# A change to a kernel

A Trainium2 kernel in raw Bass. Each change is traced through the code before it is run; then its result is given, and at the end why.

## The inputs

From the reference program:

~~~python
D_MODEL = 1024
BATCH = 1
SEQ = 512
DEPTH = 2
DEC_BATCH = 1
DEC_SEQ = 64
PAST_LEN = 256
CHUNK = 64
N_MIXERS = 2
N_LAYERS_A = (DEPTH + 1) // 2
N_LAYERS_B = DEPTH // 2
HEAD_DIM = 64
N_HEADS_A = 16
N_KV_A = 4
GQA_REP = N_HEADS_A // N_KV_A
N_IDX_HEADS = 8
IDX_DIM = 64
IDX_ROPE_DIM = 32
TOPK_CAP = 256
N_HEADS_B = 16
D_FF = -(-8 * D_MODEL // (3 * 256)) * 256
ROPE_THETA = 10000.0
QBLOCK = 128
EPS = 1e-6
FORGET_BIAS_MEAN = 3.0
A_WIDTHS = (N_HEADS_A * HEAD_DIM, N_KV_A * HEAD_DIM, N_KV_A * HEAD_DIM, N_IDX_HEADS * IDX_DIM, IDX_DIM, N_IDX_HEADS)
A_IN = sum(A_WIDTHS)
B_INNER = N_HEADS_B * HEAD_DIM
B_WIDTHS = (B_INNER, B_INNER, B_INNER, B_INNER, N_HEADS_B)
B_IN = sum(B_WIDTHS)
kernel_name = "dsa_fox_streaming_encoder_step"
_drawn_inputs = setup_inputs
def setup_inputs(seed: int = 0) -> dict:
    key = jax.random.key(seed)
    ks = jax.random.split(key, 24)
    def nrm(k, shape, s):
        return jax.random.normal(k, shape, jnp.float32) * s
    d = D_MODEL
    return {
        "x_prompt": nrm(ks[0], (BATCH, SEQ, d), 1.0),
        "x_sample": nrm(ks[1], (DEC_BATCH, DEC_SEQ, d), 1.0),
        "cache_a_k": nrm(ks[2], (N_LAYERS_A, DEC_BATCH, PAST_LEN, N_KV_A, HEAD_DIM), 1.0),
        "cache_a_v": nrm(ks[3], (N_LAYERS_A, DEC_BATCH, PAST_LEN, N_KV_A, HEAD_DIM), 1.0),
        "cache_a_kidx": nrm(ks[4], (N_LAYERS_A, DEC_BATCH, PAST_LEN, IDX_DIM), 1.0),
        "cache_b_k": nrm(ks[5], (N_LAYERS_B, DEC_BATCH, PAST_LEN, N_HEADS_B, HEAD_DIM), 1.0),
        "cache_b_v": nrm(ks[6], (N_LAYERS_B, DEC_BATCH, PAST_LEN, N_HEADS_B, HEAD_DIM), 1.0),
        "cache_b_logf": jax.nn.log_sigmoid(FORGET_BIAS_MEAN + nrm(ks[7], (N_LAYERS_B, DEC_BATCH, PAST_LEN, N_HEADS_B), 1.0)),
        "c_prompt": nrm(ks[8], (BATCH, d), 1.0),
        "c_sample": nrm(ks[9], (DEC_BATCH, d), 1.0),
        "w_ada": nrm(ks[10], (DEPTH, d, 6 * d), 0.5 * d ** -0.5),
        "b_ada": nrm(ks[11], (DEPTH, 6 * d), 0.01),
        "g_mix": 1.0 + nrm(ks[12], (DEPTH, d), 0.02),
        "g_ffn": 1.0 + nrm(ks[13], (DEPTH, d), 0.02),
        "w_in_a": nrm(ks[14], (N_LAYERS_A, d, A_IN), d ** -0.5),
        "w_out_a": nrm(ks[15], (N_LAYERS_A, N_HEADS_A * HEAD_DIM, d), (N_HEADS_A * HEAD_DIM) ** -0.5),
        "w_in_b": nrm(ks[16], (N_LAYERS_B, d, B_IN), d ** -0.5),
        "b_forget": FORGET_BIAS_MEAN + nrm(ks[17], (N_LAYERS_B, N_HEADS_B), 0.1),
        "w_out_b": nrm(ks[18], (N_LAYERS_B, B_INNER, d), B_INNER ** -0.5),
        "w_ffn_in": nrm(ks[19], (DEPTH, d, 2 * D_FF), d ** -0.5),
        "w_ffn_out": nrm(ks[20], (DEPTH, D_FF, d), D_FF ** -0.5),
        "w_ada_final": nrm(ks[21], (d, 2 * d), 0.5 * d ** -0.5),
        "b_ada_final": nrm(ks[22], (2 * d,), 0.01),
        "g_final": 1.0 + nrm(ks[23], (d,), 0.02),
    }
def setup_inputs(seed=0):
    import zlib
    import numpy as np
    out = dict(_drawn_inputs(seed))
    spreads = {}
    factors = {'cache_b_k': 4.822,
     'cache_b_v': 3.725,
     'cache_b_logf': 8.0,
     'b_ada': 3.345,
     'g_mix': 2.806,
     'g_ffn': 7.159,
     'b_ada_final': 4.275,
     'g_final': 3.028}
    for name, (base, spread) in spreads.items():
        noise = np.random.default_rng([zlib.crc32(name.encode()), seed]).standard_normal(out[name].shape)
        drawn = base * np.exp(spread * noise) if base else spread * noise
        out[name] = __import__('jax').numpy.asarray(drawn.astype(out[name].dtype))
    for name, factor in factors.items():
        out[name] = (out[name] * factor).astype(out[name].dtype)
    return out
~~~

## The kernel

This version passes the check below. Parts that the changes do not touch are left out, as marked.

~~~python
from contextlib import ExitStack
import numpy as np
import concourse.bass as bass
from concourse import mybir
from concourse.alu_op_type import AluOpType as ALU
F32 = mybir.dt.float32
F32R = mybir.dt.float32r
BF16 = mybir.dt.bfloat16
ACT = mybir.ActivationFunctionType
ds = bass.ds
P = 128
D = 1024
NP_, NS = 512, 64
TOK = NP_ + NS
HALF = TOK // 2
# ... lines 16 to 19 left out
KT = D // P
NQT = NP_ // P
PAIRS = 8
# ... lines 23 to 44 left out
U_FG = U_F0B + KT
U_B = U_FG + 1
U_OB = U_B + 4 * PAIRS
# ... lines 48 to 54 left out
FIRST = (0, N_A, N_ALL, N_ALL + N_A, 2 * N_ALL)
# ... lines 56 to 118 left out
ACT_N0, ACT_N1, ACT_N2, ACT_OB, ACT_N3 = 0, KT, 3 * KT, 5 * KT, 6 * KT
# ... lines 120 to 129 left out
def host_constants():
# ... lines 131 to 135 left out
    for half in (32, 16):
# ... lines 137 to 140 left out
        for h in range(2):
            for d in range(2 * half):
                row = 64 * h + d
                first = d < half
# ... lines 145 to 149 left out
def encoder_step(nc, i, o):
    ctx = ExitStack()
    with ctx:
        def sem(name):
            return ctx.enter_context(nc.semaphore(name))
        def sb(name, shape, dt=F32, scope=ctx):
            return scope.enter_context(nc.sbuf_tensor(name, shape, dt))
        x = sb("x", [P, KT, TOK])
        act_hi = sb("act_hi", [P, KT, TOK], F32R)
        act_lo = sb("act_lo", [P, KT, TOK], F32R)
# ... lines 160 to 179 left out
        rinv = sb("rinv", [P, 4, 3])
# ... lines 181 to 234 left out
        qo = sb("qo", [P, PAIRS, TOK])
# ... lines 236 to 292 left out
        kS_b = sb("kS_b", [P, 2, NK], scope=b)
        vS_b = sb("vS_b", [P, 2, 7, P], scope=b)
        vTb_b = sb("vTb_b", [P, TOK], scope=b)
# ... lines 296 to 302 stand in the diff
        S = ctx.enter_context(nc.psum_tensor("S", [P, 2, 512], F32))
        T = ctx.enter_context(nc.psum_tensor("T", [P, 512], F32))
        O = ctx.enter_context(nc.psum_tensor("O", [P, 512], F32))
        y_bank = [T[:, :], O[:, :], lin[:, 0, 0, :], lin[:, 0, 1, :], lin[:, 1, 0, :], lin[:, 1, 1, :]]
# ... lines 307 to 317 left out
        lin_free = [sem("lin_free0"), sem("lin_free1")]
# ... lines 319 to 325 left out
        t_ready, t_free = sem("t_ready"), sem("t_free")
# ... lines 327 to 329 left out
        y_done, f_done, acthi_done, act_ready = sem("y_done"), sem("f_done"), sem("acthi_done"), sem("act_ready")
# ... lines 331 to 341 left out
        pv_done, o_free = sem("pv_done"), sem("o_free")
        o_copied = sem("o_copied")
        hidhi_done, hid_ready, silu_done = sem("hidhi_done"), sem("hid_ready"), sem("silu_done")
        z_done, lf_act, lf_dve = sem("z_done"), sem("lf_act"), sem("lf_dve")
        cum_out = sem("cum_out")
# ... lines 347 to 353 stand in the diff
        sp_done, x1_done, sv_step, sg_done, hf_done = (
            sem("sp_done"), sem("x1_done"), sem("sv_step"), sem("sg_done"), sem("hf_done"))
# ... lines 356 to 360 left out
        def lin_u(u, cut=HALF):
            return lin[:, u % 2, :, :].rearrange("p b c -> p (b c)")[:, 512 - cut:512 - cut + TOK]
        def half_tok(h):
            return slice(0, NB) if h == 0 else slice(NB, TOK)
# ... lines 365 to 387 left out
        def probs(pr, k, e):
            return pr[:, PR[k] + e * (k + 1) * P:PR[k] + (e + 1) * (k + 1) * P]
        def free_count(u):
            return u // 2 + 1
# ... lines 392 to 400 left out
        def _(sp):
# ... lines 402 to 409 left out
            def ada_load(n):
                sp.wait_ge(ada_used, max(n - 3, min(n - 1, KT)))
                if n == KT + 2:
                    sp.wait_ge(act_ready, ACT_N0 + KT)
# ... lines 414 to 430 left out
            def mid_load(r, kt, it=0, guard=None):
                if guard is not None:
                    sp.wait_ge(mid_acc, 4 * it + guard)
                sp.dma_start(ada_raw[:, r, :], i["w_ada"][1, ds(kt * P, P), MID:MID + 2 * D]).then_inc(mid_in[r], 16)
# ... lines 435 to 562 left out
            sp.wait_ge(act_ready, ACT_N2 + 2 * KT)
            sp.dma_start(lfc[:, :, :], i["cache_b_logf"][0, 0].rearrange("(t p) h -> p t h", p=P)).then_inc(lfc_in, 16)
            def kv_cache_load(par, pair, it=0, guard=True):
                if guard:
                    sp.wait_ge(pv_done, 8 * it + guard)
                cols = ds(pair * P, P)
# ... lines 569 to 591 left out
            mid_load(0, 0)
            mid_load(1, 1)
            for c in range(1, 4):
                w_load(U_B + 4 + c, wb[:, c * D + P:c * D + 2 * P], KT, P)
            with sp.Fori(0, PAIRS // 2 - 1) as it:
                for r in range(2):
                    pair = 2 * it + r + 2
                    for c in range(4):
                        w_load(U_B + 8 + 4 * r + c, wb[:, ds(pair * P + c * D, P)], KT, P, it, 8)
# ... lines 601 to 607 stand in the diff
                h, t = j % 2, j // 2
                sp.wait_ge(y_free[j % 2], j // 2 + 1)
                dst = o["y_p"][0, t * P:(t + 1) * P, :] if t < 4 else o["y_s"][0]
# ... lines 611 to 615 left out
        def _(pe):
            def lin_part(u, part, kt, m, hi, lo, it=0, per=0, ready=None, some=None, at=None):
                steps = [(p, t) for p in range(3) for t in range(kt)]
                if part is not None:
                    a, b = ((0, 6), (6, 9), (9, 12), (0, 4), (4, 8), (8, 12))[part]
                    steps = steps[a * kt // 4:b * kt // 4]
                if some is not None:
                    steps = some
                if steps[0] == (0, 0):
                    pe.wait_ge(whi_done, per * it + u + 1)
                    if u < 2:
                        for h in range(2):
                            pe.wait_ge(xt_free[h], 4 + (u == 0))
                    if u >= 2:
                        pe.wait_ge(lin_free[u % 2], (per // 2) * it + u // 2)
                for p, t in steps:
                    if (p, t) == (1, 0):
                        pe.wait_ge(wlo_sem(u), per * it + lo_count(u))
                    if ready is not None and p != 1:
                        have, base = ready[p // 2]
                        pe.wait_ge(have, base + t + 1)
                    w = (w_lo if p == 1 else w_hi)[:, u % 2, t * m:(t + 1) * m]
                    for h in range(2):
                        tok = slice(h * HALF, (h + 1) * HALF)
                        last = nc.tensor.matmul(lin_u(u)[0:m, tok], w, (lo if p == 2 else hi)[:, at(t) if at else t, tok],
                                                start=(p == 0 and t == 0), stop=(p == 2 and t == kt - 1))
                if steps[-1] == (2, kt - 1):
                    last.then_inc(mm_done, 1)
            def half_part(u, h, kt, m, hi, lo, steps, base=None, count=False):
                tok = half_tok(h)
                if steps[0] == (0, 0) and h == 0:
                    pe.wait_ge(whi_done, u + 1)
                    pe.wait_ge(lin_free[u % 2], u // 2)
                for p, t in steps:
                    if (p, t) == (1, 0) and h == 0:
                        pe.wait_ge(wlo_sem(u), lo_count(u))
                    if base is not None and p != 1:
                        pe.wait_ge(acthi_done if p == 0 else act_ready, base + KT * h + t + 1)
# ... lines 654 to 693 left out
            def split_ready(base):
                return (acthi_done, base), (act_ready, base)
# ... lines 696 to 1005 left out
            def out_stage(u0, kt, ready, hi, lo, collect, nz=None, rest=None, pairs=0, at=None):
                for m in range(KT if nz is None else KT - 2):
                    if pairs and m < 2:
                        pe.wait_ge(sv_step, step(pairs - 1, S_C21 if m else S_C12))
                    some = [(p, t) for p in range(3) for t in range(kt)]
                    if m == 0 and rest is not None:
                        some = rest
                    have = ready if m == 0 else None
                    if m - 1 in collect:
                        lin_part(u0 + m, None, kt, P, hi, lo, ready=have, some=some[:kt], at=at)
                        sum_transpose(collect[m - 1])
                        some = some[kt:]
# ... lines 1018 to 1023 left out
            def product(n, i):
                q = 7 * n + i
                first = n in FIRST
# ... lines 1027 to 1094 left out
            def k_tokens(half, par, kp, t, it=0, tper=0, per=0):
                t_use(t + half, it, tper)
                if half == 0:
                    pe.wait_ge(lin_free[kp % 2], (per // 2) * it + free_count(kp))
# ... lines 1099 to 1106 left out
            def v_tokens(half, vp, t, it=0, tper=0, per=0):
                if half == 0:
                    pe.wait_ge(lin_free[vp % 2], (per // 2) * it + free_count(vp))
# ... lines 1110 to 1125 left out
            s_unit(0, 0, 32, 0, 8, qS_b[:, 0, :], kS_b[:, 0, :],
                   [(lin_free[U_B % 2], free_count(U_B)), (t_free, T_B0 + 2)], True)
            linear(U_B + 3)
            v_tokens(0, U_B + 2, T_B0 + 3)
            v_tokens(1, U_B + 2, T_B0 + 3)
            def b_ready(u, par, rnd, it, per):
                return [(lin_free[u % 2], (per // 2) * it + free_count(u)),
# ... lines 1133 to 1140 stand in the diff
                    for k in range(4):
                        n = 32 + 4 * r + k
                        u = U_B + 4 * (r + 1) + k
                        t = T_B + 13 * r + (0, 3, 5, 9)[k]
# ... lines 1145 to 1151 stand in the diff
                            ready = []
                            if k2 == 0:
                                ready = b_ready(U_B + 4 * r2, r2 % 2, 1 + r2 // 2, it, 8)
                                ready.append((t_free, 26 * it + T_B + 13 * r + 9))
                            s_unit(k2, r2 % 2, n + 1, it, 8, qS_b[:, r2 % 2, :], kS_b[:, r2 % 2, :], ready, True)
# ... lines 1157 to 1164 stand in the diff
                                k_tokens(half, (r + 1) % 2, u - 1, T_B + 13 * r + 7, it, 26, 8)
                            if k == 3:
                                v_tokens(half, u - 1, T_B + 13 * r + 11, it, 26, 8)
                            lin_part(u, 1 + half, KT, P, act_hi, act_lo, it, 8)
# ... lines 1169 to 1171 left out
            out_stage(U_OB, KT, split_ready(ACT_OB), act_hi, act_lo, {0: 3, 1: 4}, 3, [(p, KT - 1) for p in range(3)])
            ffn_stage(1, 3, ACT_N3, {4: 6}, {2: 7})
            def out_tile(j):
# ... lines 1175 to 1179 left out
                if j == 2:
                    pe.wait_ge(lin_free[0], U_END // 2)
                if j == 4:
                    pe.wait_ge(lin_free[1], U_END // 2)
# ... lines 1184 to 1195 left out
        def _(act):
            A = nc.scalar.activation
            def split_hi(u, n, it=0, per=0):
                act.wait_ge(raw_in[u % 2], 16 * ((per // 2) * it + u // 2 + 1))
                if u >= 2:
                    act.wait_ge(mm_done, per * it + u - 1)
                A(w_hi[:, u % 2, 0:n], w_raw[:, u % 2, 0:n], ACT.Copy).then_inc(whi_done, 1)
# ... lines 1203 to 1207 left out
            act.wait_ge(t_free, 1)
# ... lines 1209 to 1216 left out
            def norm0():
                A(root[:, 5:6], eps[:, 0:1], ACT.Sqrt)
                act.wait_ge(ss_done, 1)
                A(root[:, 0:5], ss_tok[:, 0:5], ACT.Sqrt, scale=1.0 / D, bias=eps[:, 0:1]).then_inc(root_done, 1)
# ... lines 1221 to 1223 left out
                for kt in range(KT):
# ... lines 1225 to 1227 left out
                    last.then_inc(acthi_done, 1)
# ... lines 1229 to 1233 left out
            def root_half(nz, h):
                act.wait_ge(ss_done, norm_count(nz, h))
                cols = slice(0, 2) if h == 0 else slice(2, 5)
                A(root[:, cols], S[:, 0, cols], ACT.Sqrt, scale=1.0 / D, bias=eps[:, 0:1]).then_inc(root_done, 1)
# ... lines 1238 to 1272 left out
            N = KT * P
# ... lines 1274 to 1338 left out
            act.wait_ge(t_free, T_KIW + 1)
# ... lines 1340 to 1349 left out
            act.wait_ge(t_free, T_V0 + 4)
# ... lines 1351 to 1371 left out
            def pT_evac(k, t, n, it, per, tper, pT):
# ... lines 1373 to 1375 left out
                if k == 0:
                    A(pT[:, :, 0:P], T[:, 0:2 * P].rearrange("p (e c) -> p e c", e=2), ACT.Copy).then_inc(t_free, 1)
                else:
                    A(pT[:, 0, 0:(k + 1) * P], T[:, 0:(k + 1) * P], ACT.Copy).then_inc(t_free, 1)
            exp_unit(0, 0, 0, 0, pr_a, ps_a)
            exp_unit(1, 1, 0, 0, pr_a, ps_a)
            def out_copy(n):
                k, pair = n % 4, n // 4
                if k == 0:
                    act.wait_ge(so_ready, pair + 1)
                    A(qo[:, pair, NP_:TOK], T[:, 2 * P:2 * P + NS], ACT.Copy).then_inc(o_copied, 1)
                if k == 3:
                    act.wait_ge(pv_done, n + 1)
                    A(qo[:, pair, 0:NP_], O[:, :], ACT.Copy).then_inc(o_copied, 1)
# ... lines 1390 to 1397 left out
            act.wait_ge(o_free, PAIRS)
            act.wait_ge(ohi_done, PAIRS - 1)
            A(act_hi[:, PAIRS - 1, :], qo[:, PAIRS - 1, :], ACT.Copy).then_inc(ohi_done, 1)
            def o_hi(first, end):
                if first == 0:
                    act.wait_ge(mm_done, U_OB)
                act.wait_ge(o_free, PAIRS + end)
                for kt in range(first, end):
                    A(act_hi[:, kt, :], qo[:, kt, :], ACT.Copy).then_inc(acthi_done, 1)
            def sum_evac(hb):
                act.wait_ge(ada_used, 3 * KT + hb + 1)
                act.wait_ge(t_ready, (T_H[hb - 1] if hb else T_ADA2) + 1)
# ... lines 1410 to 1416 stand in the diff
                        act.wait_ge(lin_free[(u0 + m) % 2], free_count(u0 + m))
                        square(nz, m)
# ... lines 1419 to 1422 left out
            def in_tile(u0, hid_base, j, ahead):
# ... lines 1424 to 1427 left out
                A(sg[:, :], lin_u(u, HALF if j else NB), ACT.Silu).then_inc(lin_free[u % 2], 1)
                ahead()
                act.wait_ge(lin_free[(u + 1) % 2], free_count(u + 1))
# ... lines 1431 to 1519 left out
            A(zb[:, :], lin_u(U_FG, NB)[0:16, :], ACT.Identity, bias=bias_f[:, 0:1])\
                .then_inc(lin_free[U_FG % 2], 1)
            act.wait_ge(lin_free[U_FG % 2], free_count(U_FG))
            A(eb[:, :], zb[:, :], ACT.Abs).then_inc(lf_act, 1)
            act.wait_ge(lf_act, 1)
            A(eb[:, :], eb[:, :], ACT.Exp, scale=-1.0).then_inc(lf_act, 1)
            split_hi(U_B + 1, N)
            act.wait_ge(lf_dve, 2)
            A(lb[:, :], ub[:, :], ACT.Ln).then_inc(lf_act, 1)
            def q_evac(par, u, it=0, per=0, cut=HALF):
                act.wait_ge(mm_done, per * it + u + 1)
                A(qS_b[:, par, :], lin_u(u, cut), ACT.Copy).then_inc(lin_free[u % 2], 1)
            def v_evac_b(u, it=0, per=0):
                act.wait_ge(mm_done, per * it + u + 1)
# ... lines 1534 to 1540 stand in the diff
                    act.wait_ge(kv_sent, sent)
                A(kout_b[:, 0:4, :], T[:, :].rearrange("p (t c) -> p t c", t=4), ACT.Copy).then_inc(t_free, 1)
                act.wait_ge(t_ready, tper * it + t + 2)
                A(kout_b[0:NS, 4, :], T[0:NS, 0:P], ACT.Copy)
                A(kS_b[:, par, NP_:NP_ + PAST], T[:, P:3 * P], ACT.Copy).then_inc(t_free, 1)
                act.wait_ge(t_free, tper * it + t + 2)
                cols = ds(pair * P, P)
                act.dma_start(o["b_k_p"][0, 0].rearrange("(t p) h d -> p t (h d)", p=P)[:, :, cols], kout_b[:, 0:4, :])\
                    .then_inc(kv_sent, 16)
                act.dma_start(o["b_k_s"][0, 0].rearrange("p h d -> p (h d)")[:, cols], kout_b[0:NS, 4, :])\
                    .then_inc(kv_sent, 16)
            def v_tokens_evac(par, pair, t, it=0, tper=0):
                act.wait_ge(t_ready, tper * it + t + 1)
                A(vS_b[:, par, 0:3, :], T[:, 0:3 * P].rearrange("p (t c) -> p t c", t=3), ACT.Copy).then_inc(t_free, 1)
                act.wait_ge(t_ready, tper * it + t + 2)
                A(vS_b[:, par, 3, :], T[:, 0:P], ACT.Copy)
                A(vS_b[0:NS, par, 6, :], T[0:NS, P:2 * P], ACT.Copy).then_inc(t_free, 1)
                act.wait_ge(t_free, tper * it + t + 2)
                cols = ds(pair * P, P)
# ... lines 1560 to 1566 left out
            act.wait_ge(mm_done, U_B + 2)
            A(kS_b[:, 0, 0:NP_], lin_u(U_B + 1)[:, 0:NP_], ACT.Copy)
            A(kS_b[:, 0, NP_ + PAST:NK], lin_u(U_B + 1)[:, NP_:TOK], ACT.Copy)\
                .then_inc(lin_free[(U_B + 1) % 2], 1)
# ... lines 1571 to 1576 left out
            A(lf_tok[0:NS, 4, :], T[0:NS, 64:80], ACT.Copy).then_inc(t_free, 1)
            act.wait_ge(t_free, T_LFO + 1)
# ... lines 1579 to 1582 left out
            g_evac(0, U_B + 3)
            v_tokens_evac(0, 0, T_B0 + 3)
            def b_body(it, last_turn):
                for r in range(2):
                    nxt = not (last_turn and r == 1)
                    for k in range(4):
                        n = 32 + 4 * r + k
                        u = U_B + 4 * (r + 1) + k
                        t = T_B + 13 * r + (0, 3, 5, 9)[k]
                        if not nxt:
# ... lines 1593 to 1605 stand in the diff
                                q_evac(par2, u, it, 8)
                            if k == 2:
                                k_tokens_evac(par2, pair2, T_B + 13 * r + 7, 64 * (2 * it + r + 1), it, 26)
                                v_evac_b(u, it, 8)
                            if k == 3:
                                v_tokens_evac(par2, pair2, T_B + 13 * r + 11, it, 26)
                                g_evac(par2, u, it, 8)
# ... lines 1613 to 1615 left out
            o_hi(KT - 1, KT)
# ... lines 1617 to 1637 left out
        def _(pool):
            TT, TS, CP = nc.gpsimd.tensor_tensor, nc.gpsimd.tensor_scalar, nc.gpsimd.tensor_copy
            def split_lo(u, n, it=0, per=0):
                pool.wait_ge(whi_done, per * it + u + 1)
                TT(w_lo[:, u % 2, 0:n], w_raw[:, u % 2, 0:n], w_hi[:, u % 2, 0:n].bitcast(F32), ALU.subtract)\
                    .then_inc(wlo_pool, 1)
# ... lines 1644 to 1655 left out
            def sum_square(nz, m, it=0, per=0):
                pool.wait_ge(sq_done, per * it + sq_base(nz) + m + 1)
                pool.wait_ge(ssq_done, per * it + ssq_base(nz) + m + 1)
                TT(ssq[:, :], ssq[:, :], sq[:, m % 2, :], ALU.add).then_inc(ssq_done, 1)
# ... lines 1660 to 1662 left out
            def rope(u):
# ... lines 1664 to 1670 left out
                TT(par, par, tables[:, 1, :], ALU.mult).then_inc(rope_step, 1)
                TT(raw, raw, tables[:, 0, :], ALU.mult).then_inc(rope_step, 1)
# ... lines 1673 to 1681 left out
                TT(dst, raw, par, ALU.add).then_inc(rope_done, 1)
            N = KT * P
# ... lines 1684 to 1699 left out
            def split_pair(pair):
                pool.wait_ge(o_free, pair + 1)
                CP(act_hi[:, pair, :], qo[:, pair, :]).then_inc(ohi_done, 1)
                pool.wait_ge(ohi_done, pair + 1)
                TT(act_lo[:, pair, :], qo[:, pair, :], act_hi[:, pair, :].bitcast(F32), ALU.subtract).then_inc(olo_done, 1)
# ... lines 1705 to 1716 left out
            def lo_part(n, i):
# ... lines 1718 to 1720 left out
                TT(ring(w_lo, q), raw, ring(w_hi, q).bitcast(F32), ALU.subtract).then_inc(ws_lo_p, 1)
# ... lines 1722 to 1746 left out
            pool.wait_ge(o_free, PAIRS)
# ... lines 1748 to 1750 left out
            for c in range(5):
                split_lo(U_B + c, N)
# ... lines 1753 to 1757 left out
            def b_body(it, last_turn):
                for r in range(2):
                    for k in range(4):
                        if not (last_turn and r == 1):
                            split_lo(U_B + 4 * (r + 1) + k + 1, N, it, 8)
# ... lines 1763 to 1771 stand in the diff
            ffn_stage(1, 0, 4)
        @block.vector
        def _(dve):
# ... lines 1775 to 1782 left out
            V.tensor_copy(vecs[:, :], T[:, 0:P]).then_inc(t_free, 1)
            dve.wait_ge(t_ready, 2)
            V.tensor_copy(gains[:, :], T[:, 0:40]).then_inc(t_free, 1)
# ... lines 1786 to 1790 left out
            def cache_keys(h):
                dve.wait_ge(t_ready, T_KC + h + 1)
                V.tensor_copy(kT4[:, 2 * h:2 * h + 2, NP_:NP_ + PAST],
                              T[:, :].rearrange("p (g c) -> p g c", g=2)).then_inc(t_free, 1)
            def ada_mods(b, t):
                dve.wait_ge(t_ready, t + 1)
                V.tensor_tensor(mods[:, 16 * b:16 * b + 16, :].rearrange("p (j c) s -> p j c s", j=4),
                                T[:, :].rearrange("p (c j s) -> p j c s", c=4, j=4)[:, :, :, 0:2],
                                vecs[:, 16 * b:16 * b + 16].rearrange("p (j c a) -> p j c a", j=4, a=1)
                                .broadcast_to([P, 4, 4, 2]), ALU.add).then_inc(t_free, 1)
            def multiplier(nz, t):
                dve.wait_ge(t_free, t + 1)
                V.scalar_tensor_tensor(mulA[:, nz, :, :], mods[:, SCALE[nz]:SCALE[nz] + KT, :], 1.0,
                                       gains[:, GAIN[nz]:GAIN[nz] + KT].rearrange("p (k a) -> p k a", a=1)
                                       .broadcast_to([P, KT, 2]), ALU.add, ALU.mult).then_inc(muls_step, 1)
# ... lines 1806 to 1814 left out
            def norm0():
                dve.wait_ge(root_done, 1)
                V.reciprocal(rstd[:, :], root[:, 0:5]).then_inc(rstd_done, 1)
# ... lines 1818 to 1825 left out
                for kt in range(KT):
                    dve.wait_ge(acthi_done, ACT_N0 + kt + 1)
                    for c0, c1, st, _ in parts:
                        last = low_part(0, kt, c0, c1, st)
                    last.then_inc(act_ready, 1)
            def recip_half(nz, h):
                dve.wait_ge(root_done, norm_count(nz, h))
                cols = slice(0, 2) if h == 0 else slice(2, 5)
                V.reciprocal(rstd[:, cols], root[:, cols]).then_inc(rstd_done, 1)
# ... lines 1835 to 1842 left out
            def low_half(nz, act_base, h, first, end):
                for kt in range(first, end):
                    dve.wait_ge(acthi_done, act_base + KT * h + kt + 1)
# ... lines 1846 to 1851 left out
            def rope_idx(u):
# ... lines 1853 to 1859 left out
                V.tensor_tensor(raw, raw, tables[0:rows, 2, :], ALU.mult).then_inc(ropev_step, 1)
# ... lines 1861 to 1865 left out
                else:
                    V.tensor_tensor(qiT[:, u - U_QI, :], raw, par, ALU.add).then_inc(rope_done, 1)
            def score_sum(n):
# ... lines 1869 to 1872 left out
                for e in range(2):
                    w = wi_t[0:rows, tt, 2 * j + e:2 * j + e + 1]
                    if j == 0 and e == 0:
                        V.tensor_scalar(dst, rel[0:rows, n % 2, 0, 0:nk], w, None, ALU.mult).then_inc(sc_step, 1)
# ... lines 1877 to 1913 left out
            V.tensor_scalar(sc[0:NS, SOFF:], sc[0:NS, SOFF:], TAKEN, NEG, ALU.not_equal, ALU.mult).then_inc(mask_done, 1)
# ... lines 1915 to 1918 left out
            def max_unit(k, n, it, per, pr, ps, bias, bias_s, bank):
                dve.wait_ge(s_done, per * it + n + 1)
                tick(n % 8)
                nk, c0 = (k + 1) * P, 384 if k == 0 else 0
                def one(out, in0, in1, acc):
                    return V.tensor_tensor_reduce(out=out, in0=in0, in1=in1, scale=-QSCALE, scalar=3.4e38,
                                                  op0=ALU.add, op1=ALU.min, accum_out=acc)
                if k == 0:
                    for e in range(2):
                        r = slice(64 * e, 64 * e + 64)
                        one(ps[r, :], bank[r, e, 0:PAST + NS], bias_s(e, r), negmax[r, 0, 2:3])
                for e in range(2):
                    last = one(probs(pr, k, e), bank[:, e, c0:c0 + nk], bias(e, k, nk), negmax[:, k, e:e + 1])
                last.then_inc(max_done, 1)
            def norm_unit(k, n, it, per, pr, ps):
                dve.wait_ge(exp_done, per * it + n + 1)
                w = 3 if k == 0 else 2
# ... lines 1936 to 1944 stand in the diff
                if n >= 1:
                    dve.wait_ge(pv_done, per * it + n)
                if k == 0:
                    V.tensor_copy(pTs[:, 0:2, :], T[:, 0:2 * P].rearrange("p (b c) -> p b c", b=2))
                    V.tensor_copy(pTs[0:NS, 2, :], T[0:NS, 2 * P:3 * P]).then_inc(t_free, 1)
                else:
                    V.tensor_copy(pT[:, 1, 0:(k + 1) * P], T[:, 0:(k + 1) * P]).then_inc(t_free, 1)
# ... lines 1952 to 1965 left out
            def recip_a(n):
# ... lines 1967 to 1969 left out
                V.reciprocal(rinv[:, k, 0:w], rowsum[:, k, 0:w]).then_inc(rinv_done, 1)
            def out_a(n):
# ... lines 1972 to 1979 left out
                if k == 3:
                    dve.wait_ge(o_copied, 2 * pair + 2)
                    V.tensor_tensor(qo[:, pair, 0:NP_], qo[:, pair, 0:NP_], R, ALU.mult).then_inc(o_free, 1)
# ... lines 1983 to 1998 left out
            V.tensor_tensor(act_lo[:, PAIRS - 1, :], qo[:, PAIRS - 1, :], act_hi[:, PAIRS - 1, :].bitcast(F32),
                            ALU.subtract).then_inc(olo_done, 1)
            def residual_tile(u0, gate, r, it=0, per=0):
# ... lines 2002 to 2009 left out
                last.then_inc(lin_free[u % 2], 1)
# ... lines 2011 to 2020 left out
            def tick_free(u, c):
                V.memset(cell[:, c:c + 1], 0.0).then_inc(lin_free[u % 2], 1)
# ... lines 2023 to 2037 left out
            def half_sum(k):
# ... lines 2039 to 2043 left out
                for e in range(2):
                    if kt == 0:
                        V.tensor_scalar(acc[:, e, :], sum_raw(k), cs_w[:, 0, e:e + 1], None, ALU.mult).then_inc(ada_acc, 1)
                    else:
                        dve.wait_ge(ada_acc, 2 * k - 1 + e)
                        V.scalar_tensor_tensor(acc[:, e, :], sum_raw(k), cs_w[:, kt, e:e + 1], acc[:, e, :],
                                               ALU.mult, ALU.add).then_inc(ada_acc, 1)
            def mid_sum(r, e, pair, it):
                if e == 0:
                    dve.wait_ge(mid_in[r], 16 * it + 16)
                dve.wait_ge(mid_acc, 4 * it + 2 * r + e + 1 + (e == 0 and r == 0))
                V.scalar_tensor_tensor(acc_mid[:, e, :], ada_raw[:, r, :],
                                       cs_w[:, ds(pair, 1), e:e + 1].rearrange("p a c -> p (a c)"),
                                       acc_mid[:, e, :], ALU.mult, ALU.add).then_inc(mid_acc, 1)
            def sum_mods(hb):
                dve.wait_ge(t_ready, T_H[hb] + 1)
                m0 = 48 + 8 * hb
                V.tensor_tensor(mods[:, m0:m0 + 8, :].rearrange("p (j c) s -> p j c s", j=2),
                                T[:, 0:256].rearrange("p (c j s) -> p j c s", c=4, j=2)[:, :, :, 0:2],
                                vecs[:, m0:m0 + 8].rearrange("p (j c a) -> p j c a", j=2, a=1)
                                .broadcast_to([P, 2, 4, 2]), ALU.add).then_inc(t_free, 1)
            def split_lo(u, n):
                dve.wait_ge(whi_done, u + 1)
                V.tensor_tensor(w_lo[:, u % 2, 0:n], w_raw[:, u % 2, 0:n], w_hi[:, u % 2, 0:n].bitcast(F32), ALU.subtract)\
# ... lines 2068 to 2074 stand in the diff
                    if m - 1 in collect:
                        sum_mods(collect[m - 1])
                        if collect[m - 1] == 4:
# ... lines 2078 to 2083 left out
                    residual_tile(u0, gate, m)
                if nz is not None:
                    split_lo(u0 + KT - 1, n)
# ... lines 2087 to 2095 left out
            def t_part(layer, nz, j):
                cut, end = NP_ - HALF, HALF
# ... lines 2098 to 2118 left out
            def t_lo(layer, j):
                if j == 2:
                    dve.wait_ge(th_done, 4 * layer + 2)
                    V.tensor_tensor(T_lo[:, 2, :, :], T_raw[:, 2, :, :], T_hi[:, 2, :, :].bitcast(F32),
                                    ALU.subtract).then_inc(tl_v, 1)
                else:
                    dve.wait_ge(th_done, 4 * layer + 4)
                    V.tensor_tensor(act_lo[:, 0:4, HALF:TOK], T4_raw[:, :, :], act_hi[:, 0:4, HALF:TOK].bitcast(F32),
                                    ALU.subtract).then_inc(tl_v, 1)
# ... lines 2128 to 2206 left out
            def ffn_stage(layer, nz, gate, collect, sums, k0):
                u0, base, n0 = U_IN[layer], 2 * HT * layer, layer * N_ALL
                def full_gate(t, cut=HALF):
                    u = u0 + 2 * t
                    dve.wait_ge(mm_done, u + 2)
                    dve.wait_ge(lin_free[u % 2], free_count(u))
                    V.tensor_tensor(hf[:, :], sg[:, :], lin_u(u + 1, cut), ALU.mult).then_inc(lin_free[(u + 1) % 2], 1)
# ... lines 2214 to 2218 left out
                def first_sums(n):
                    dve.wait_ge(t_free, T_ADA3 if n < N_A else T_H[(0, 5, 6)[half_of(n) - 1]] + 1)
# ... lines 2221 to 2268 left out
            V.tensor_copy(lfs[:, 0:PAST], T[0:16, 0:PAST]).then_inc(t_free, 1)
            chain(V.tensor_copy(lfs[:, PAST:], lb[:, NP_:TOK]))
            dve.wait_ge(t_free, T_LF + 1)
            chain(V.tensor_tensor_scan(cum[:, 0:NP_], one_row[:, 0:NP_], lb[:, 0:NP_], 0.0, ALU.mult, ALU.add))
            chain(V.tensor_tensor_scan(cum[:, NP_:], one_row[:, 0:PAST + NS], lfs[:, :], 0.0, ALU.mult, ALU.add))
            chain(V.tensor_scalar(cum[:, :], cum[:, :], -1.0 / QSCALE, None, ALU.mult))
            assert steps[0] == LF_CUM
            def k_evac(par, u, it=0, per=0):
                dve.wait_ge(mm_done, per * it + u + 1)
# ... lines 2278 to 2295 stand in the diff
                    for k in range(4):
                        n = 32 + 4 * r + k
                        u = U_B + 4 * (r + 1) + k
                        t = T_B + 13 * r + (0, 3, 5, 9)[k]
                        if not nxt:
                            t = T_B + 13 * r + (0 if k == 0 else 1 + 2 * k)
                        par2 = (r + 1) % 2
                        if not (last_turn and r == 1 and k == 3):
                            p2 = (r + (k == 3)) % 2
                            max_unit((k + 1) % 4, n + 1, it, 8, pr_b, ps_b, bias_b(p2), bias_bs(p2), S)
                        pT_evac(k, t + 1, n, it, 8, 26, pT_b, pTs_b)
                        if not (last_turn and r == 1 and k == 3):
# ... lines 2308 to 2343 stand in the diff
            u0 = U_F1B
            residual_half(u0, 88, 4, KT - 2, 0)
            residual_half(u0, 88, 4, KT - 1, 0)
# ... lines 2347 to 2395 left out
~~~

## The check

Each version is built for the chip and then run in the instruction-level simulator with its race detector on. The run must end, and the outputs must be finite and agree with the reference within bounds. A version can fail by a data race, a semaphore race, a deadlock, NaN or inf, wrong values, a read of memory that it has not written, or a refusal by the build. The simulator fills memory that was never written with NaN and refuses most reads of bytes that still belong to an earlier tile.

## Change 1, to the kernel above

~~~diff
--- before.py
+++ after.py
@@ -296,7 +296,7 @@
         kout_b = sb("kout_b", [P, 5, P], scope=b)
         kc_b = sb("kc_b", [P, 2, 2, P], scope=b)
         bk = sb("bk", [P, 2, 2, NK], scope=b)
-        gsig = sb("gsig", [P, 2, TOK], scope=b)
+        gate_t = sb("gate_t", [P, 2, TOK], scope=b)
         lf_tok = sb("lf_tok", [P, 5, 16], scope=b)
         b.close()
         lin = ctx.enter_context(nc.psum_tensor("lin", [P, 2, 2, 512], F32))
@@ -347,7 +347,6 @@
         bk_in = [sem("bk_in0"), sem("bk_in1")]
         kvc_in = [sem("kvc_in0"), sem("kvc_in1")]
         lfc_in = sem("lfc_in")
-        gsig_step = sem("gsig_step")
         y_ready, y_sent = sem("y_ready"), sem("y_sent")
         pair_in = [sem("pair_in0"), sem("pair_in1")]
         s_sum, ws_hi, ws_lo_p, ws_lo_v = sem("s_sum"), sem("ws_hi"), sem("ws_lo_p"), sem("ws_lo_v")
@@ -601,7 +600,7 @@
                         if c == 1:
                             bias_load(r, pair, it, 4 * (PAIRS + r) + 4)
                             kv_cache_load(r, pair, it, 4 * (PAIRS + r) + 4)
-                    mid_load(r, pair, it, 2 * r + 4)
+                            mid_load(r, pair, it, 2 * r + 4)
             out_stage_loads(U_OB, i["w_out_b"][0], KT, SUMS_OB, K_OB)
             ffn_loads(1)
             for j in range(10):
@@ -1133,8 +1132,11 @@
                         (lin_free[(u + 1) % 2], (per // 2) * it + free_count(u + 1)),
                         (bk_in[par], 32 * it * (per > 0) + 32 * rnd)]
             OB_STEPS = [(p, t) for p in range(3) for t in range(KT - 1)]
+            OB_CUTS = (0, 4, 4, 7, 11, 14, 21)
             def ob_early(c):
-                lin_part(U_OB, None, KT, P, act_hi, act_lo, ready=split_ready(ACT_OB), some=OB_STEPS[3 * c:3 * c + 3])
+                some = OB_STEPS[OB_CUTS[c]:OB_CUTS[c + 1]]
+                if some:
+                    lin_part(U_OB, None, KT, P, act_hi, act_lo, ready=split_ready(ACT_OB), some=some)
             def b_body(it, last_turn):
                 for r in range(2):
                     nxt = not (last_turn and r == 1)
@@ -1145,7 +1147,7 @@
                         if not nxt:
                             t = T_B + 13 * r + (0 if k == 0 else 1 + 2 * k)
                         if not nxt and k >= 1:
-                            ob_early(2 * k - 1)
+                            ob_early(2 * k - 2)
                         t_unit(k, 0, r, n, t, it, 8, 26, pr_b, ps_b)
                         if not (last_turn and r == 1 and k == 3):
                             k2, r2 = (k + 1) % 4, r + (k == 3)
@@ -1157,8 +1159,8 @@
                         t_unit(k, 1, r, n, t + 1, it, 8, 26, pr_b, ps_b)
                         if nxt:
                             lin_part(u, 0, KT, P, act_hi, act_lo, it, 8)
-                        else:
-                            ob_early(2 * k)
+                        elif k >= 1:
+                            ob_early(2 * k - 1)
                         pv_unit(k, n, PAIRS + r, t + 1, it, 8, 26, pT_b, pTs_b, vS_b[:, r, :, :], True)
                         for half in range(2 if nxt else 0):
                             if k == 2:
@@ -1410,7 +1412,8 @@
                 A(ada_row[0:64, :], O[0:64, :], ACT.Copy).then_inc(ada_row_done, 1)
             def out_stage(u0, n, n_next, collect, nz=None):
                 for m in range(KT - 1):
-                    split_hi(u0 + m + 1, n)
+                    if u0 + m != U_OB:
+                        split_hi(u0 + m + 1, n)
                     if m - 1 in collect:
                         sum_evac(collect[m - 1])
                     if nz is not None and m < KT - 2:
@@ -1534,7 +1537,7 @@
                 A(vTb_b[:, :], lin_u(u), ACT.Copy).then_inc(lin_free[u % 2], 1)
             def g_evac(par, u, it=0, per=0):
                 act.wait_ge(mm_done, per * it + u + 1)
-                A(gsig[:, par, :], lin_u(u), ACT.Exp, scale=-1.0).then_inc(lin_free[u % 2], 1)
+                A(gate_t[:, par, :], lin_u(u), ACT.Tanh, scale=0.5).then_inc(lin_free[u % 2], 1)
             def k_tokens_evac(par, pair, t, sent, it=0, tper=0):
                 act.wait_ge(t_ready, tper * it + t + 1)
                 if sent is not None:
@@ -1593,13 +1596,13 @@
                             t = T_B + 13 * r + (0 if k == 0 else 1 + 2 * k)
                         par2 = (r + 1) % 2
                         pair2 = 2 * it + r + 1
-                        if not nxt and k == 0:
-                            o_hi(0, 3)
                         pT_evac(k, t, n, it, 8, 26, pT_b)
-                        if not nxt and k < 2:
-                            o_hi(3 * (k + 1), min(3 * (k + 2), KT - 1))
                         if not (last_turn and r == 1 and k == 3):
                             exp_unit((k + 1) % 4, n + 1, it, 8, pr_b, ps_b)
+                        if not nxt and k < 2:
+                            o_hi(4 * k, (4, KT - 1)[k])
+                        if not nxt and k == 2:
+                            split_hi(U_OB + 1, N)
                         if nxt:
                             split_hi(u + 1, N, it, 8)
                             if k == 0:
@@ -1763,9 +1766,6 @@
             with pool.Fori(0, PAIRS // 2 - 1) as it:
                 b_body(it, False)
             b_body(PAIRS // 2 - 1, True)
-            for kt in range(KT - 1):
-                pool.wait_ge(acthi_done, ACT_OB + kt + 1)
-                TT(act_lo[:, kt, :], qo[:, kt, :], act_hi[:, kt, :].bitcast(F32), ALU.subtract).then_inc(act_ready, 1)
             pool.wait_ge(o_free, 2 * PAIRS)
             pool.wait_ge(kv_sent, 16 * 4 * PAIRS)
             out_stage(U_OB, N, 3)
@@ -1936,9 +1936,9 @@
                 V.reciprocal(rinv[:, k, 0:w], rowsum[:, k, 0:w]).then_inc(rinv_done, 1)
                 dve.wait_ge(rinv_done, per * it + n + 1)
                 for e in range(2):
-                    last = V.tensor_scalar(probs(pr, k, e), probs(pr, k, e), rinv[:, k, e:e + 1], None, ALU.mult)
+                    last = V.tensor_scalar(probs(pr, k, e), probs(pr, k, e), rinv[:, k, e:e + 1], 0.5, ALU.mult, ALU.mult)
                 if k == 0:
-                    last = V.tensor_scalar(ps[:, :], ps[:, :], rinv[:, 0, 2:3], None, ALU.mult)
+                    last = V.tensor_scalar(ps[:, :], ps[:, :], rinv[:, 0, 2:3], 0.5, ALU.mult, ALU.mult)
                 last.then_inc(norm_done, 1)
             def pT_evac(k, t, n, it, per, tper, pT, pTs):
                 dve.wait_ge(t_ready, tper * it + t + 1)
@@ -2068,7 +2068,7 @@
                     .then_inc(wlo_vec, 1)
             def out_stage(u0, n, gate, collect, sums, k0, nz=None, last=None):
                 for m in range(KT if nz is None else KT - 2):
-                    if m + 1 < KT:
+                    if m + 1 < KT and u0 + m != U_OB:
                         split_lo(u0 + m + 1, n)
                     for k in range(k0 + sum(sums[:m]), k0 + sum(sums[:m + 1])):
                         half_sum(k)
@@ -2278,18 +2278,20 @@
                 V.tensor_copy(kS_b[:, par, 0:NP_], lin_u(u)[:, 0:NP_])
                 V.tensor_copy(kS_b[:, par, NP_ + PAST:NK], lin_u(u)[:, NP_:TOK])\
                     .then_inc(lin_free[u % 2], 1)
-            def gate(par, u, it=0, per=0):
-                dve.wait_ge(lin_free[u % 2], (per // 2) * it + free_count(u))
-                V.tensor_scalar(gsig[:, par, :], gsig[:, par, :], 1.0, None, ALU.add).then_inc(gsig_step, 1)
-            def gate_piece(r, piece, it):
-                if piece == 0:
-                    dve.wait_ge(gsig_step, 12 * it + 6 * r + 1)
-                cols = slice(NP_, TOK) if piece == 0 else slice((piece - 1) * P, piece * P)
-                V.reciprocal(gsig[:, r, cols], gsig[:, r, cols]).then_inc(gsig_step, 1)
+            def gated(pair, r, it, c0, c1, out):
+                u = U_B + 4 * r + 3
+                dve.wait_ge(lin_free[u % 2], 4 * it + free_count(u))
+                return V.scalar_tensor_tensor(qo[:, ds(pair, 1), c0:c1].rearrange("p a c -> p (a c)"), gate_t[:, r, c0:c1],
+                                              1.0, out, ALU.add, ALU.mult)
             def bias_b(par):
                 return lambda e, k, nk: bk[:, par, e, 0:nk]
             def bias_bs(par):
                 return lambda e, r: bk[r, par, e, NP_:NK]
+            def o_lo(first, end):
+                for kt in range(first, end):
+                    dve.wait_ge(acthi_done, ACT_OB + kt + 1)
+                    V.tensor_tensor(act_lo[:, kt, :], qo[:, kt, :], act_hi[:, kt, :].bitcast(F32), ALU.subtract)\
+                        .then_inc(act_ready, 1)
             def b_body(it, last_turn):
                 for r in range(2):
                     nxt = not (last_turn and r == 1)
@@ -2308,36 +2310,30 @@
                             norm_unit((k + 1) % 4, n + 1, it, 8, pr_b, ps_b)
                         pair = 2 * it + r
                         if k == 0:
-                            gate_piece(r, 0, it)
-                            dve.wait_ge(gsig_step, 12 * it + 6 * r + 2)
                             dve.wait_ge(t_ready, 26 * it + t + 3)
-                            V.tensor_tensor(qo[:, ds(pair, 1), NP_:TOK].rearrange("p a c -> p (a c)"), T[:, 0:NS],
-                                            gsig[:, r, NP_:TOK], ALU.mult).then_inc(t_free, 1)
-                        gate_piece(r, k + 1, it)
-                        if k in (0, 2):
+                            gated(pair, r, it, NP_, TOK, T[:, 0:NS]).then_inc(t_free, 1)
+                        if last_turn and r == 0:
+                            mid_sum(k // 2, k % 2, pair + k // 2, it)
+                        elif k in (0, 2) and not last_turn:
                             mid_sum(r, k // 2, pair, it)
                         if k == 3:
-                            dve.wait_ge(gsig_step, 12 * it + 6 * r + 6)
                             dve.wait_ge(pv_done, 8 * it + n + 1)
-                            V.tensor_tensor(qo[:, ds(pair, 1), 0:NP_].rearrange("p a c -> p (a c)"), O[:, :],
-                                            gsig[:, r, 0:NP_], ALU.mult).then_inc(o_free, 1)
+                            gated(pair, r, it, 0, NP_, O[:, :]).then_inc(o_free, 1)
                         if nxt and k == 1:
                             k_evac(par2, u, it, 8)
-                        if nxt and k == 3:
-                            gate(par2, u, it, 8)
+                        if not nxt and k in (1, 2):
+                            o_lo((0, 3)[k - 1], (3, KT - 1)[k - 1])
+                        if not nxt and k == 2:
+                            split_lo(U_OB + 1, KT * P)
             dve.wait_ge(bk_in[0], 32)
             dve.wait_ge(cum_out, 16)
             dve.wait_ge(t_ready, T_LFO + 1)
             max_unit(0, 32, 0, 8, pr_b, ps_b, bias_b(0), bias_bs(0), S)
             norm_unit(0, 32, 0, 8, pr_b, ps_b)
-            gate(0, U_B + 3)
             with dve.Fori(0, PAIRS // 2 - 1) as it:
                 b_body(it, False)
             b_body(PAIRS // 2 - 1, True)
-            dve.wait_ge(acthi_done, ACT_OB + KT)
-            dve.wait_ge(act_ready, ACT_OB + KT - 1)
-            V.tensor_tensor(act_lo[:, KT - 1, :], qo[:, KT - 1, :], act_hi[:, KT - 1, :].bitcast(F32), ALU.subtract)\
-                .then_inc(act_ready, 1)
+            o_lo(KT - 1, KT)
             out_stage(U_OB, KT * P, 64, {0: 3, 1: 4}, SUMS_OB, K_OB, 3)
             norm_halves(U_OB, 64, 3, ACT_N3)
             ffn_stage(1, 3, 88, ({4: 6}, {2: 7}), SUMS_F1, K_F1)
~~~

### Trace

1. Hunks in order.
- `gsig` becomes `gate_t`, same shape; semaphore `gsig_step` goes.
- SP: `mid_load` moves under `if c == 1`.
- PE: `OB_CUTS` regroups the 21 `OB_STEPS`; the calls shift to k = 1..3.
- ACT: `out_stage` skips one `split_hi`; `g_evac` uses Tanh; `o_hi` moves behind `exp_unit`; `split_hi(U_OB + 1, N)` moves to k = 2.
- Pool: its `act_lo` loop goes.
- DVE: `norm_unit` gains 0.5; `out_stage` skips one `split_lo`; `gate` and `gate_piece` become `gated`; `o_lo` is new; `mid_sum` is rescheduled in the last turn.

2. Values. The old gate was 1/(1+exp(-x)). The new one is 0.5·(1+tanh(x/2)), the same function. Probabilities carry the 0.5, for both `probs` and `ps`, so O and T[:, 0:NS] hold half the attention. `gated` computes (gate_t + 1.0)·out, and the halves agree. Does layer A also pass through `norm_unit`? The printed calls pass only `pr_b, ps_b`; layer A normalises through `recip_a` and `out_a`. Values hold on the printed lines.

3. Operands. `scalar_tensor_tensor(out, in0, 1.0, in1, ADD, MULT)` follows the argument order of `multiplier`. in0 is SBUF and in1 is PSUM (T or O); the Trainium skill's PSUM page allows VectorE one PSUM tensor input. Shapes are [P, 64] and [P, 512] on all three operands. The `tensor_scalar` has a [P,1] pointer and an fp32 immediate, which the skill's scalar-operand page permits. Legal.

4. Is `gate_t` written before `gated` reads it? For r = 0, it = 0: `g_evac(0, U_B + 3)` raises `lin_free[u % 2]` to free_count(U_B+3), which `gated` awaits as 4·0+free_count. For r = 0, it = 1: the writer was unit U_B+11 of trip 0, count 4·0+free_count(U_B+11) = 4+free_count(U_B+3), equal to the wait. For r = 1, it = 3: the writer is U_B+7 of the same trip, count 12+free_count(U_B+7), again equal. On that parity DVE's `k_evac` alternates with ACT's `g_evac`, but the next matmul into the slot waits for the previous `lin_free`, so no other increment can supply the count. Closed.

5. Overwriting `gate_t`. At (it, 0, k=3) ACT writes row 1, last read by `gated(..., O)` at (it-1, 1, k=3). That read increments `o_free`. The O bank is rewritten for the next pair before k = 3; the wait inside `pv_unit` is not printed. The old code read `gsig` by the same final instruction with the same increment, so the path through `o_free`, PE and `mm_done` has the same ends. The removed `gsig_step` waits only ordered DVE with itself over in-place updates, which no longer exist.

6. `mid_load`. At (it, r) it now follows `kv_cache_load`, which needs `pv_done` 8it+4(8+r)+4, hence k = 3 of that pair. DVE issues the `mid_sum` of k = 2 before the k = 3 `pT_evac` that pv needs. The guard 4it+2r+4 is therefore reachable without the later c = 2, 3 loads.

7. Last-turn `mid_sum`, it = 3, with `mid_acc` at 14. Calls (0,0), (0,1), (1,0), (1,1) run at r = 0, k = 0..3. Their waits are 14, 14, 15, 16; the counts before them are 14, 15, 16, 17. Pairs are 6, 6, 7, 7. `mid_in[1]` must reach 64: one load up front plus three in the loop gives 64, and the last (it = 2, r = 1, guard 14) precedes this turn's weight loads in SP's queue. The order of sums and total 18 are unchanged.

8. PE groups. Cuts give 0–4, empty, 4–7, 7–11, 11–14, 14–21, called as c = 0,1 / 2,3 / 4,5: every step once and in order. The empty group is skipped by `if some:`, so `steps[0]` is safe. The (0,0) waits run in c = 0 and the (1,0) wait in c = 3. `start` and `stop` remain on (0,0) and (2,7); `rest` supplies t = 7. The two halves lie at columns 224–511 of one bank and 0–287 of the next, so neither start clears the other's group.

9. Could c = 0 deadlock? PE at k = 1 wants `acthi_done` ACT_OB+4. ACT gives it at k = 0 after `pT_evac(0)` and `exp_unit(1)`, which need `s_unit(1)` from PE's k = 0. `o_free` 12 is already there. c = 2 wants +7, given at ACT's k = 1 after `exp_unit(2)`, fed by PE's k = 1. c = 5 at k = 3 wants `act_ready` +7: DVE runs `o_lo(0, 3)` at k = 1 and `o_lo(3, 7)` at k = 2, awaiting ACT's k = 0 and k = 1 copies. No cycle.

10. `act_hi` and `act_lo` overwrite. `o_hi(0, 4)` waits `mm_done` U_OB, so units through U_B+31 have read both. `o_lo` waits `acthi_done`, so it inherits that wait. Its read of `qo` is ordered by DVE's `o_free`, ACT's wait and `acthi_done` back to DVE, covering the same-engine read-after-write that DRAIN does not protect. `act_ready` enters at 8+16+16 = 40 = ACT_OB and rises by 8, now from DVE alone.

11. Early split. U_OB itself is split at (r=0, k=3) by ACT and Pool. `split_hi(U_OB + 1)` waits `mm_done` U_OB and sets `whi_done` to U_OB+2, exactly DVE's wait, which also frees the `w_lo` slot. ACT reaches it after `exp_unit(3)`, fed by DVE's `max_unit(3)` earlier in k = 2. Is the raw tile there? `out_stage_loads` is not printed, but formerly this split preceded every half-sum of the stage, so its load could not depend on those. Whether that load waits for something after k = 2 is not visible. Both `out_stage` skips hit only m = 0 of U_OB, and the split stays on DVE, so `wlo_vec` numbering is kept.

12. Pool's removed block waited only on `acthi_done`; its following waits on `o_free` 16 and `kv_sent` stay.

13. No fault was found. The riskiest new access is DVE's early `split_lo(U_OB + 1, KT * P)`, closed by `dve.wait_ge(whi_done, u + 1)` behind ACT's `mm_done` wait. The residual risk is a hang through the unprinted loads. The forecast is a pass.

Verdict before the run: it passes the check (chance of passing: 84 in 100).

### Result

The version passed the check.

## Why change 1 passed

A near version deadlocked:

~~~text
DeadlockException: Deadlock detected!
simulate(): machine quiescent with 14 timeline(s) still parked — deadlock:
  Core 0: PE waits for ACT, ACT waits for PE.
  The program has branches, so an instruction said to be still to come may never run.
  Core 0: PE is stuck at I-8222 (Matmult, kernel.py:639): acthi_done (Sem160) is 42 and must be >= 43. ACT I-14050 (Activation, kernel.py:1406) would add 1, but comes 4 instructions after I-14044, where ACT is stuck; 21 more instructions would add to it.
[cut]
~~~

From that version to this one:

~~~diff
--- before.py
+++ after.py
@@ -1133,7 +1133,9 @@
                         (bk_in[par], 32 * it * (per > 0) + 32 * rnd)]
             OB_STEPS = [(p, t) for p in range(3) for t in range(KT - 1)]
-            OB_CUTS = (0, 3, 7, 10, 14, 17, 21)
+            OB_CUTS = (0, 4, 4, 7, 11, 14, 21)
             def ob_early(c):
-                lin_part(U_OB, None, KT, P, act_hi, act_lo, ready=split_ready(ACT_OB), some=OB_STEPS[OB_CUTS[c]:OB_CUTS[c + 1]])
+                some = OB_STEPS[OB_CUTS[c]:OB_CUTS[c + 1]]
+                if some:
+                    lin_part(U_OB, None, KT, P, act_hi, act_lo, ready=split_ready(ACT_OB), some=some)
             def b_body(it, last_turn):
                 for r in range(2):
@@ -1598,6 +1600,6 @@
                         if not (last_turn and r == 1 and k == 3):
                             exp_unit((k + 1) % 4, n + 1, it, 8, pr_b, ps_b)
-                        if not nxt and k < 3:
-                            o_hi((0, 2, 5)[k], (2, 5, KT - 1)[k])
+                        if not nxt and k < 2:
+                            o_hi(4 * k, (4, KT - 1)[k])
                         if not nxt and k == 2:
                             split_hi(U_OB + 1, N)
@@ -2316,6 +2318,4 @@
                             mid_sum(r, k // 2, pair, it)
                         if k == 3:
-                            if not nxt:
-                                o_lo(5, KT - 1)
                             dve.wait_ge(pv_done, 8 * it + n + 1)
                             gated(pair, r, it, 0, NP_, O[:, :]).then_inc(o_free, 1)
@@ -2323,5 +2323,5 @@
                             k_evac(par2, u, it, 8)
                         if not nxt and k in (1, 2):
-                            o_lo((0, 2)[k - 1], (2, 5)[k - 1])
+                            o_lo((0, 3)[k - 1], (3, KT - 1)[k - 1])
                         if not nxt and k == 2:
                             split_lo(U_OB + 1, KT * P)
~~~

The riskiest place is the PE queue of the last turn, where `ob_early` runs ahead of the `t_unit` and `s_unit` calls that feed ACT. Every copy that `ob_early` awaits must come earlier on ACT than any instruction needing PE's later work.

The near version broke this. Its cuts began 0, 3, so `ob_early(0)` at k = 1 needed t = 0, 1, 2, that is `acthi_done` 43 from `ACT_OB` = 40. ACT's k = 0 copied only `(0, 2)`, giving 42, the value in the message. The third copy stood in `o_hi` at k = 1, behind `pT_evac` and `exp_unit(2)`, which need the `t_unit` and `s_unit` that PE issues after `ob_early(0)`. That closes "PE waits for ACT, ACT waits for PE". The message does not say what I-14044 is; it is likely in that `pT_evac` or `exp_unit`.

Here `OB_CUTS` starts 0, 4 and `o_hi(4 * k, (4, KT - 1)[k])` copies four tiles at k = 0, giving 44. `ob_early(1)` is empty. `ob_early(2)` at k = 2 needs 47, which ACT's k = 1 supplies after `exp_unit(2)`, fed by PE's k = 1. The near version's `ob_early(1)` wanted 47 at k = 1, while its ACT reached 47 only at k = 2: likely a second cycle, not run.

The deciding rule, in-order queues waiting on each other's later increments, is visible in the code and confirmed by the message.

On a chip. No chip run of this version is shown, and a pass in the simulator leaves that open.

The trace in hindsight. The forecast was right. Step 9 decided it: it paired each `ob_early` demand (+4, then +7) with the ACT copy that supplies it, the relation the near version violated. No conclusion of a step is false, but step 7 words one point too broadly: in SP's queue the last `mid_load` stands behind the weight loads c = 0 and 1 of its pair, which the last turn uses, and precedes only c = 2, 3 and the loads after the loop. The recount agrees: 44 and 47 for `acthi_done`, 40 for `ACT_OB`, 64 for `mid_in[1]`, columns 224–511 and 0–287. Step 13 named the early `split_lo` as the riskiest access, whereas the near run shows that the schedule of step 9 was. Step 5 rested on the unprinted waits of `pv_unit`, step 11 on the unprinted `out_stage_loads`, and step 7's opening count of 14 on an initial 2 not printed. The pass settles these for the simulator only.

To carry over. When matmuls of a later stage are interleaved into an earlier loop, compute for each inserted group the highest semaphore value it awaits, and check that the supplying engine reaches that value before any instruction that needs work queued behind the group.
